# A change to a kernel

A Trainium2 kernel in raw Bass. Each change is traced through the code before it is run; then its result is given, and at the end why.

## The inputs

From the reference program:

~~~python
D_MODEL = 1024
BATCH = 1
SEQ = 1024
DEPTH = 2
DEC_BATCH = 8
DEC_SEQ = 4
PAST_LEN = 2048
PAGE_SIZE = 128
N_MIXERS = 2
N_MLA_LAYERS = (DEPTH + 1) // 2
N_RWKV_LAYERS = DEPTH // 2
N_META = 16
D_FF = 4 * D_MODEL
RMS_EPS = 1e-6
NEG_INF = -1e30
MLA_HEADS = 8
QK_NOPE = 128
QK_ROPE = 64
V_HEAD = 128
Q_LORA = 3 * D_MODEL // 8
KV_LORA = D_MODEL // 4
ROPE_THETA = 10000.0
ATTN_SCALE = (QK_NOPE + QK_ROPE) ** -0.5
Q_BLOCK = 128
RWKV_HEAD = 64
RWKV_HEADS = D_MODEL // RWKV_HEAD
DECAY_LORA = 64
AAA_LORA = 64
GATE_LORA = 128
GN_EPS = 64e-5
kernel_name = 'mla_rwkv7_hybrid_step'
~~~

The reference program's inputs, by name, type and shape:

~~~text
x_prompt: float32 [1, 1024, 1024]
x_sample: float32 [8, 4, 1024]
cache_kv_latent: float32 [1, 160, 128, 256]
cache_k_rope: float32 [1, 160, 128, 64]
state_wkv: float32 [1, 8, 16, 64, 64]
state_shift: float32 [1, 8, 1024]
page_table: int32 [8, 16]
meta_tokens: float32 [16, 1024]
norm_mix: float32 [2, 1024]
norm_ffn: float32 [2, 1024]
norm_final: float32 [1024]
mla_w_qkv_a: float32 [1, 1024, 704]
mla_q_a_norm: float32 [1, 384]
mla_kv_a_norm: float32 [1, 256]
mla_w_q_b: float32 [1, 384, 1536]
mla_w_kv_b: float32 [1, 256, 2048]
mla_w_o: float32 [1, 1024, 1024]
rwkv_mu: float32 [1, 6, 1024]
rwkv_w_r: float32 [1, 1024, 1024]
rwkv_w_k: float32 [1, 1024, 1024]
rwkv_w_v: float32 [1, 1024, 1024]
rwkv_w_o: float32 [1, 1024, 1024]
rwkv_decay_w0: float32 [1, 1024]
rwkv_decay_w1: float32 [1, 1024, 64]
rwkv_decay_w2: float32 [1, 64, 1024]
rwkv_a_w0: float32 [1, 1024]
rwkv_a_w1: float32 [1, 1024, 64]
rwkv_a_w2: float32 [1, 64, 1024]
rwkv_g_w1: float32 [1, 1024, 128]
rwkv_g_w2: float32 [1, 128, 1024]
rwkv_k_k: float32 [1, 1024]
rwkv_k_a: float32 [1, 1024]
rwkv_r_k: float32 [1, 16, 64]
rwkv_ln_w: float32 [1, 1024]
rwkv_ln_b: float32 [1, 1024]
ffn_w_up: float32 [2, 1024, 4096]
ffn_w_down: float32 [2, 4096, 1024]
~~~

## The kernel

This version passes the check below. Parts that the changes do not touch are left out, as marked.

~~~python
from contextlib import ExitStack
import concourse.bass as bass
from concourse import mybir
F32 = mybir.dt.float32
F32R = mybir.dt.float32r
I32 = mybir.dt.int32
ALU = mybir.AluOpType
ACT = mybir.ActivationFunctionType
AX = mybir.AxisListType.X
P = 128
D = 1024
KT = D // P
# ... lines 13 to 19 left out
TAIL = T - 8 * P
# ... lines 21 to 100 left out
    def __init__(self, sem, n=0):
        self.sem, self.n, self.i, self.step, self.start = sem, n, None, 0, 0
# ... lines 103 to 111 left out
    def add(self, ins, by=1):
# ... lines 113 to 119 left out
        self.eng, self.banks, self.filled, self.drained = eng, banks, Tally(filled), drained
    def bank(self, free=False, ahead=0):
        n = self.filled.n + ahead
        if n >= len(self.banks) and not free:
            self.eng.wait_ge(self.drained, self.filled.value(len(self.banks) - 1 - ahead))
        return self.banks[n % len(self.banks)]
    def done(self, ins):
        self.filled.add(ins)
    def wait_drained(self, back=0):
        self.eng.wait_ge(self.drained, self.filled.value(back))
class Beat:
    def __init__(self, sem, per=1, base=0):
        self.sem, self.per, self.base, self.tally = sem, per, base, None
    def wait(self, eng, chunk, n=None):
# ... lines 134 to 139 left out
        self.eng, self.banks, self.filled, self.drained = eng, banks, filled, Tally(drained)
    def bank(self):
        self.eng.wait_ge(self.filled, self.drained.value(-1))
        return self.banks[self.drained.n % len(self.banks)]
# ... lines 144 to 146 left out
    def do(self, ins, tally=None):
        self.last = self.order if tally is None else tally
        self.last.add(ins)
    def settle(self):
        self.eng.wait_ge(self.last.sem, self.last.value())
def program(nc, A, O):
    ctx = ExitStack()
    with ctx:
# ... lines 155 to 158 left out
        bank = ctx.enter_context(nc.psum_tensor("bank", [P, 8, 512], F32))
# ... lines 160 to 164 left out
        hT = sb("hT", [P, KT, T])
# ... lines 166 to 180 left out
        def tiles_of(layer, at):
# ... lines 182 to 193 left out
            u_hi, u_lo = [[exact(f"{part}{layer}_{p}", first, 4, PIECES[p][1]) for p, first in enumerate(at[part])] for part in ("u_hi", "u_lo")]
# ... lines 195 to 236 left out
        def tab(name, rows=P):
# ... lines 238 to 243 left out
        token_rows = [c_in(D) for _ in range(8)]
# ... lines 245 to 260 left out
        scale_diag = [of_tokens(w) for _, w in PIECES]
# ... lines 262 to 290 left out
        cT = [n4(3, 512) for _ in range(2)]
# ... lines 292 to 297 left out
        past = [m3(NPG, KVL + ROPE) for _ in range(3)]
# ... lines 299 to 305 left out
        class Feed:
            def __init__(self, at, tiles):
# ... lines 308 to 315 left out
                self.wlo32 = [{name: tile(at[w][2 * n + 1], 4, P) for n, (name, _) in enumerate(SEVEN)} for w in ("w", "w_2")]
                self.raw = tile(at["raw"], KT, FG)
                self.halves = [tile(at[raw], 4, 2, 2 * P) for raw in ("raw", "raw_2")]
                self.t32 = [{name: tile(at["t_lo"][s][n], 2, TS) for n, (_, name) in enumerate(SEVEN)} for s in range(2)]
# ... lines 320 to 325 left out
                self.first_sums = {"S3": t1[:, :, TS:TS + P], "S1": t1[:, :, TS + P:TS + 2 * P]} if at is FEED_AT[0] else {}
# ... lines 327 to 329 left out
                self.raw_u = [tile(first, 4, w) for first, (_, w) in zip(at["u_lo"], PIECES)]
# ... lines 331 to 337 left out
        def raw_block(f, name, half=None):
# ... lines 339 to 353 left out
        w_raw = [g(KT, 256) for _ in range(2)]
        g(2 * KT * 256)
        w_mu = g(KT, P)
        stage = [g(NT * 256) for _ in range(2)]
# ... lines 358 to 363 left out
        AR = [zx(8, 2, P)]
        Bt, Kt, rate = [zx(8, P) for _ in range(3)]
# ... lines 366 to 370 left out
        rc, kc, sw, pinc, pinv, cum, kk, kx = [q(8, P) for _ in range(8)]
# ... lines 372 to 377 left out
        X4, XW6 = q(512), q(512)
        w_gate = q(D)
        assert q.at <= BASE - KT * FG - KT * T
        lnw, lnb = q(D), q(D)
# ... lines 382 to 385 left out
        TT, low_a, low_x, XD, XD32, XE32 = q(512), q(256), q(256), q(512), q(256), q(256)
        assert q.at - values_at >= 2 * D and q.at <= w_lo_at + KT * 256
        Sm, S = q(8, P), q(8, P)
# ... lines 389 to 393 left out
        Btok = q(D)
# ... lines 395 to 399 left out
        Ktok = q(D)
# ... lines 401 to 408 left out
        MA = [ma_0, hx[:, 2048:4096]]
        RR, NR = hx[:, 4096:5120], hx[:, 5120:7168]
        W4 = hx[:, 7168:8192]
# ... lines 412 to 424 left out
        def mix(name, rows=P):
# ... lines 426 to 456 left out
        mark = {}
        in_s, rows_s, zero_s = sem("tables_loaded"), sem("rows_loaded"), sem("zeroed")
# ... lines 459 to 468 left out
        page_s = [[sem(f"pages_loaded{i}_{n}") for n in range(4)] for i in range(3)]
# ... lines 470 to 473 left out
        def by_layer(s, per, total, first=0):
            return [Beat(s, per, layer * total + first) for layer in range(2)]
# ... lines 476 to 508 left out
        coef_b, y_b, zt_b = Beat(sem("bonus_factors")), Beat(sem("outputs_ready")), Beat(sem("z_turned"))
# ... lines 510 to 516 left out
        ka_b, e32_b, x4_b, x5_b, xt_b, kf_b = [Beat(sem("key_factor_rest"))] + [Beat(sem(n), k) for n, k in (("blocks_of_32", 2), ("spread_16", 2), ("spread_32", 2), ("spread_turned", 2), ("key_factors", 1))]
# ... lines 518 to 544 left out
        def _(pe):
# ... lines 546 to 550 left out
            def mm(out, lhsT, rhs, first, last, group=False):
                return pe.matmul(out, lhsT, rhs, start=first, stop=last, skip_group_check=group)
            def apart(semaphore, value):
                pe.wait_ge(semaphore, value)
                pe.sem_inc(narrow_s, 1)
            def turn(out, src, rows):
                return pe.transpose(out, src, ident[0:rows, 0:rows])
# ... lines 558 to 571 left out
            def sums_at(layer, q, ks, b):
                if q < 3 or ks == (0, 4):
                    folded(f"squares{layer}_{q}")
# ... lines 575 to 610 left out
            def turn_tiles(tiles):
                for t in tiles:
                    w = P if t < 8 else TAIL
                    pe.wait_ge(tile_s[t], 32 if t == 0 else 16 if t < 3 else 48 if t < 6 else 64)
                    for half, ring in enumerate((ra, rv)):
                        b = ring.bank()
                        for k in range(4):
                            ins = turn(b[:, k * w:(k + 1) * w], token_rows[t][0:w, (4 * half + k) * P:(4 * half + k + 1) * P], w)
# ... lines 619 to 669 left out
            for k in range(KT):
                ins = turn(b[:, k * NROW:(k + 1) * NROW], rows_in[0:NROW, k * P:(k + 1) * P], NROW)
# ... lines 672 to 704 left out
            def latent_tiles(tiles):
                for t in tiles:
                    w = QT if t < NQ else ND
                    b = ra.bank()
                    for k in range(2):
                        turn(b[0:w, k * P:(k + 1) * P], ckv[:, k, t * QT:t * QT + w], P)
                    ra.done(turn(b[0:w, KVL:KVL + ROPE], kfull[0:ROPE, t * QT:t * QT + w], ROPE))
# ... lines 712 to 744 left out
            def project(hh, p, when):
# ... lines 746 to 748 left out
                mark["projected"][when, hh, p] = rv.filled.n
            def two_heads(last):
                when = "last" if last else "loop"
                for hh in range(2):
                    b = ra.bank()
                    for k in range(2):
                        ins = turn(b[:, k * P:(k + 1) * P], wkv[:, k, hh * 256:hh * 256 + NOPE], P)
# ... lines 756 to 785 left out
                    def turn_probs(n_):
# ... lines 787 to 789 left out
                        for j in range(0, q + 1, 4):
                            n = min(4, q + 1 - j)
                            b = ra.bank()
                            for t in range(n):
                                ins = turn(b[0:QT, t * QT:(t + 1) * QT], probs[n_ % 3][0:QT, (j + t) * QT:(j + t + 1) * QT], QT)
# ... lines 795 to 805 left out
                    for n in range(NQ + 3):
                        if n < NQ:
                            scores(Q_ORDER[n])
                        elif hh == 0:
                            project(1, n - NQ, when)
                        elif not last:
                            if n == NQ:
                                raw_queries()
                            elif n == NQ + 1:
                                rotated(1)
                                project(0, 0, when)
                            else:
                                project(0, 1, when)
                                project(0, 2, when)
# ... lines 820 to 852 left out
            def turn_pages(n, piece):
# ... lines 854 to 856 left out
                for k, d in enumerate(depth):
                    b = ra.bank()
                    for g in range(4):
                        ins = turn(b[0:d, g * P:(g + 1) * P], past[par][:, 4 * piece + g, k * P:k * P + d], P)
# ... lines 861 to 880 left out
            def turn_probs(n):
                pe.wait_ge(exp_s, prob_t.n + n + 1)
                b = ra.bank()
                for piece in range(4):
                    ins = turn(b[:, piece * P:(piece + 1) * P], sd[n % 2][:, piece * P:(piece + 1) * P], P)
                ra.done(ins)
                b = ra.bank()
                ra.done(turn(b[0:ND, 0:ND], sd[n % 2][0:ND, 512:512 + ND], ND))
# ... lines 889 to 1096 left out
            for half in range(2):
                b = ra.bank()
                for k in range(4):
                    ins = turn(b[0:9, k * P:(k + 1) * P], nT[:, 4 * half + k, NP - 1:T:DS], P)
# ... lines 1101 to 1118 left out
            def key_sums(c, w):
                sq_b.wait(pe, c)
                rv.done(sums_by_head(rv.bank(), w))
# ... lines 1122 to 1140 left out
            def before_half(c, ar, d):
                b_b.wait(pe, c)
                on_halves(Bt, range(4 * d, 4 * d + 4), lambda rows, ct: ar[rows, ct, 0, :], P)
# ... lines 1144 to 1186 left out
            def first_chunk(blk, p):
# ... lines 1188 to 1191 left out
                if (blk, p) == (2, 0):
                    key_sums(0, P)
# ... lines 1194 to 1199 left out
            mark["chunks_a"], mark["chunks_v"] = ra.filled.n, rv.filled.n
            def turn_b_k(c, w):
                bk_b.wait(pe, c)
                for src in (Bt, Kt):
                    for half in range(2):
                        b = ra.bank()
# ... lines 1206 to 1211 stand in the diff
            def turn_bonus(w, summed_at):
                apart(a_drained, ra.filled.value(ra.filled.n - summed_at))
                b = ra.bank(free=ra.filled.n - summed_at <= 3)
                ra.done(turn(b[0:w, 0:P], bonus_rows[:, 0:w], P))
            def keep_busy(ring):
                b = ring.bank()
                mm(b[:, 0:2 * P], ident, table[:, 0:2 * P], True, True)
# ... lines 1219 to 1223 left out
            def turn_z(c, w, out):
                z_b.wait(pe, c)
                for half in range(2):
                    b = ra.bank()
                    for k in range(4):
                        ct = 4 * half + k
                        ins = turn(b[:, k * w:(k + 1) * w], out[0:w, ct * P:(ct + 1) * P], w)
# ... lines 1231 to 1242 left out
            def before_half_tail(ar, d):
                b_b.wait(pe, 8)
                tail_halves(Bt, range(4 * d, 4 * d + 4), lambda rows, ct: ar[rows, ct, 0:1, 0:TAIL], 1)
            def b_with_r(d, ar):
                on_halves(Bt, range(4 * d, 4 * d + 4), lambda rows, ct: ar[rows, ct, 1, :], P)
            def k_with_both(d, n, ar):
                on_halves(Kt, range(4 * d + 2 * n, 4 * d + 2 * n + 2),
                          lambda rows, ct: ar[rows, ct, :, :].rearrange("p a w -> p (a w)"), 2 * P)
            def narrow(ring, drained):
                apart(ring.drained, ring.filled.value(min(ring.filled.n - drained, 3)))
# ... lines 1253 to 1258 stand in the diff
                for j in range(8):
                    for rows, cols in diagonal(8 * d + j):
                        ins = mm(b[rows, j * 64:(j + 1) * 64], ma[rows, cols], X4[rows, j * 64:(j + 1) * 64], True, True)
                rv.done(ins)
                w4_at = rv.filled.n
                filler()
                if d == 1:
                    keep_busy(rv)
                b = narrow(rv, w4_at)
                for j in range(8):
                    h = 8 * d + j
                    for rows, _ in diagonal(h):
                        ins = mm(b[rows, j * 32:(j + 1) * 32], W4[rows, j * 64:(j + 1) * 64], XD[rows, h * 32:(h + 1) * 32], True, True)
                rv.done(ins)
            def level_32(c, d, ma, filler):
                apart(x5_b.sem, c * x5_b.per + d + 1)
                b = narrow(ra, ra.filled.n - 3)
                for j in range(8):
                    for rows, cols in diagonal(8 * d + j):
                        ins = mm(b[rows, j * 64:(j + 1) * 64], ma[rows, cols], X5[rows, j * 64:(j + 1) * 64], True, True)
                ra.done(ins)
                w5_at = ra.filled.n
                filler()
                xt_b.wait(pe, c, d + 1)
                keep_busy(ra)
                b = narrow(ra, w5_at)
                for j in range(8):
                    for rows, cols in diagonal(j):
                        ins = mm(b[rows, j * 64:(j + 1) * 64], W5[rows, j * 64:(j + 1) * 64], XT[rows, cols], True, True)
                ra.done(ins)
            def level_64(d, ma, fillers):
                crossed_at = ra.filled.n
                fillers[2]()
                keep_busy(ra)
                b = narrow(ra, crossed_at)
                for j in range(8):
                    ins = turn(b[0:64, j * 64:(j + 1) * 64], XT[0:64, j * P:j * P + 64], 64)
                ra.done(ins)
                turned_at = ra.filled.n
                fillers[0]()
                keep_busy(ra)
                b = narrow(ra, turned_at)
                for j in range(8):
                    h = 8 * d + j
                    ins = mm(b[64:P, j * 64:(j + 1) * 64], ma[0:64, h * P + 64:(h + 1) * P], XW6[0:64, j * 64:(j + 1) * 64], True, True)
                ra.done(ins)
                w6_at = ra.filled.n
                fillers[1]()
                b = narrow(ra, w6_at)
                for j in range(8):
                    ins = mm(b[0:64, j * 64:(j + 1) * 64], XW6[64:P, j * 64:(j + 1) * 64], XT[64:P, j * P + 64:(j + 1) * P], True, True)
                ra.done(ins)
            def chunk(c, par, nth, finish=True, prepare=True, wn=P):
                ar, v, ma = AR[par], vt[par], MA[par]
                def first_sums(d):
                    s_b.wait(pe, c)
                    b = ra.bank()
                    for k in range(4):
                        mm(b[:, k * P:(k + 1) * P], ar[:, 4 * d + k, 0, :], Sm[:, 4 * d + k, :], k == 0, False, True)
                    for j in range(8):
                        h = 8 * d + j
                        ins = mm(b[:, j * RN:(j + 1) * RN], NR[:, j * 2 * P:j * 2 * P + P],
                                 v[:, h * RN:(h + 1) * RN], False, j == 7, True)
                    ra.done(ins)
                def finals(d, taken, stated):
                    keep_busy(ra)
# ... lines 1325 to 1334 left out
                    for k in range(4):
                        ct = 4 * d + k
                        mm(b[:, k * P:(k + 1) * P], Btok[:, ct * P:(ct + 1) * P], SA[:, k * P:(k + 1) * P], True, False)
                        ins = mm(b[:, k * P:(k + 1) * P], Ktok[:, ct * P:(ct + 1) * P], v[:, ct * P:(ct + 1) * P], False, True)
# ... lines 1339 to 1345 left out
                        mm(b[:, j * RN:(j + 1) * RN], RR[:, j * P:(j + 1) * P], SA[:, j * RN:(j + 1) * RN], False, False, True)
                        ins = mm(b[:, j * RN:(j + 1) * RN], NR[:, j * 2 * P + P:j * 2 * P + 2 * P], v[:, h * RN:(h + 1) * RN],
                                 False, j == 7, True)
                    ra.done(ins)
                def nothing():
                    pass
                def when(flag, f):
# ... lines 1353 to 1369 stand in the diff
                k_with_both(1, 1, ar)
                level_16(c, 1, ma, nothing)
                if finish:
                    gates(c - 1, P)
                else:
                    for _ in range(4):
                        keep_busy(ra)
                def before(d):
                    if wn == TAIL:
# ... lines 1379 to 1381 left out
                level_32(c, 1, ma, when(prepare, lambda: before(0)))
                level_64(1, ma, [nothing, lambda: first_sums(1), when(prepare, lambda: before(1))])
                finals(1, when(finish, lambda: turn_z(c - 1, P, Y[1 - par])), nothing)
            chunk(0, 0, 0, finish=False)
# ... lines 1386 to 1388 left out
            chunk(7, 1, 3, wn=TAIL)
# ... lines 1390 to 1395 left out
            tail_halves(Bt, range(8), lambda rows, ct: ar[rows, ct, 1:2, 0:w], 1)
            bk_b.wait(pe, c)
            for d in range(2):
                tail_halves(Kt, range(4 * d, 4 * d + 4), lambda rows, ct: ar[rows, ct, :, 0:w], 2)
            mark["tail_masked"] = rv.filled.n
            bonus_sums(c, w)
            bonus_at = ra.filled.n
            turn_b_k(c, w)
            mark["tail_tokens"] = ra.filled.n
            turn_bonus(w, bonus_at)
            def turn_state(state):
                b = ra.bank()
                for m in range(4):
                    ins = turn(b[:, m * P:(m + 1) * P], state[:, 2 * m:2 * m + 2, :], P)
# ... lines 1410 to 1463 left out
            def change(n):
                b = rv.bank()
                for ct in range(8):
                    for z, rows in enumerate(halves_of):
                        cols = slice((2 * ct + z) * RN, (2 * ct + z + 1) * RN)
                        out = b[rows, turned_at_ct(ct) * RN:(turned_at_ct(ct) + 1) * RN]
                        if n == 0:
                            mm(out, Btok[0:NMETA, cols], SA_tail[0:NMETA, cols], True, False)
                            ins = mm(out, Ktok[0:NMETA, cols], v[0:NMETA, cols], False, True)
# ... lines 1473 to 1510 left out
            def turn_out(t):
                w = P if t < 8 else TAIL
                for half, ring in enumerate((ra, rv)):
                    b = ring.bank()
                    for k in range(4):
                        ins = turn(b[0:w, k * P:(k + 1) * P], hT[:, 4 * half + k, t * P:t * P + w], P)
# ... lines 1517 to 1532 left out
        def _(sp):
# ... lines 1534 to 1783 left out
            load(lnb, A["rwkv_ln_b"][0].partition_broadcast(P), mixw_t)
# ... lines 1785 to 1825 left out
            by_sample(keys_4, 0, Btok)
            by_sample(keys_4, DS, Ktok)
# ... lines 1828 to 1837 left out
            for t in range(NT):
# ... lines 1839 to 1841 left out
                elif t < 8:
# ... lines 1843 to 1848 left out
        def _(pool):
# ... lines 1850 to 1858 left out
            pool.memset(token_sq, 1.0).then_inc(zero_s, 1)
            pool.memset(rows_in[0:NROW, :], 0.0).then_inc(zero_s, 1)
# ... lines 1861 to 1875 left out
            for _ in range(2):
                meet(pool, here)
            def feed(layer):
                f = space[layer]
                def sums(out, a, b, op):
                    return pool.tensor_tensor(out, a, b, op)
                def fourth(c, half, last_use):
# ... lines 1883 to 1885 left out
                    sums(shaped(lo32["S4"], half), raw_block(f, "A12", half), shaped(s2t, half), ALU.subtract).then_inc(sum_b[layer].sem, 1)
                    wh_b[layer].wait(pool, c, 7)
                    sum_b[layer].wait(pool, c, 4)
                    sums(lo["S4"][:, :, :], lo32["S4"], hi["S4"][:, :, :].bitcast(F32), ALU.subtract).then_inc(wl_b[layer].sem, 1)
                def prepared(c, half, last_use):
                    hi, lo, lo32 = weight_tiles(f, half)
                    def split(name, src, rounded, view=lambda t: t):
                        wh_b[layer].wait(pool, c, rounded)
                        sums(view(lo[name][:, :, :]), src, view(hi[name][:, :, :]).bitcast(F32), ALU.subtract).then_inc(wl_b[layer].sem, 1)
# ... lines 1895 to 1898 left out
                    sums(shaped(lo32["S3"], half), raw_block(f, "A11", half), raw_block(f, "A21", half), ALU.subtract).then_inc(sum_b[layer].sem, 1)
# ... lines 1900 to 1902 left out
                    sums(shaped(lo32["S1"], half), raw_block(f, "A21", half), raw_block(f, "A22", half), ALU.add).then_inc(sum_b[layer].sem, 1)
                    sum_b[layer].wait(pool, c, 2)
                    sums(shaped(s2t, half), shaped(lo32["S1"], half), raw_block(f, "A11", half), ALU.subtract).then_inc(sum_b[layer].sem, 1)
# ... lines 1906 to 1917 left out
                def fold_quarter(q, ks=(0, KT)):
                    fold(f"squares{layer}_{q}", f.sq_of[q][ks], ks[1])
                def first_sums():
                    raw_loaded(pool, 0, 0, None, "A11")
                    sums(f.first_sums["S3"], raw_block(f, "A11"), raw_block(f, "A21"), ALU.subtract).then_inc(sum_b[0].sem, 1)
                    raw_loaded(pool, 0, 0, None, "A22")
                    sums(f.first_sums["S1"], raw_block(f, "A21"), raw_block(f, "A22"), ALU.add).then_inc(sum_b[0].sem, 1)
                    sum_b[0].wait(pool, 0, 2)
                    sums(s2t, f.first_sums["S1"], raw_block(f, "A11"), ALU.subtract).then_inc(sum_b[0].sem, 1)
                def first_splits():
                    hi, lo, _ = weight_tiles(f, None)
                    order = ["A11", "S3", "S2", "S1", "A12", "A22"]
                    for name in ("A11", "S2", "S3", "S1", "A12", "A22"):
                        src = s2t if name == "S2" else f.first_sums[name] if name in f.first_sums else raw_block(f, name)
                        wh_b[0].wait(pool, 0, order.index(name) + 1)
                        sums(lo[name][:, :, :], src, hi[name][:, :, :].bitcast(F32), ALU.subtract).then_inc(wl_b[0].sem, 1)
# ... lines 1934 to 1938 left out
                else:
                    first_sums()
# ... lines 1941 to 1995 left out
            def bonus(c, w):
                bk_b.wait(pool, c)
                lane.do(pool.tensor_tensor(kx[:, :, 0:w], kx[:, :, 0:w], rc[:, :, 0:w], ALU.mult))
                lane.settle()
                lane.do(pool.tensor_tensor(kx[:, :, 0:w], kx[:, :, 0:w], wide(R_RK, w), ALU.mult), bonus_b.tally)
            def bonus_terms(c, par, w, out):
                coef_b.wait(pool, c)
# ... lines 2003 to 2016 stand in the diff
                zt_b.wait(pool, c)
                pool.dma_start(z_d[:, :, bass.ds(c * P, P)], zbuf).then_inc(z_out.sem, 16)
            def chunk(c, par, finish=True, prepare=True, wn=P):
                if finish:
                    low_b.wait(pool, c)
                    bonus(c, P)
                if prepare:
                    scale_keys(c + 1, wn)
                if finish:
                    y_b.wait(pool, c - 1)
                    bonus_terms(c - 1, 1 - par, P, vt[1 - par])
                if finish:
                    group_norm(c - 1, P, Y[1 - par], vt[1 - par])
                if wn == TAIL:
                    sums_before(c + 1, wn)
                    pool.memset(XT_tail, 0.0).then_inc(zero_s, 1)
                if prepare:
                    decay_r(c + 1, 1 - par, wn)
                if wn == TAIL:
                    bonus(c + 1, wn)
                if finish:
                    store_z(c - 1)
            split_weights(0)
            for n in range(12):
# ... lines 2041 to 2046 left out
                if n == 11:
                    bonus(0, P)
# ... lines 2049 to 2055 left out
            ins.then_inc(zero_s, 1)
            chunk(0, 0, finish=False)
# ... lines 2058 to 2060 left out
            chunk(7, 1, wn=TAIL)
# ... lines 2062 to 2081 left out
        def _(act):
# ... lines 2083 to 2086 left out
            def take(dst, rows, cols, view=None):
                b = ring.bank()[0:rows, 0:cols]
                lane.do(act.copy(dst, b if view is None else view(b)), ring.drained)
# ... lines 2090 to 2101 left out
            def take_tiles(tiles):
                for t in tiles:
                    w = P if t < 8 else TAIL
                    take(hT[:, 0:4, t * P:t * P + w], P, 4 * w, lambda b: b.rearrange("p (k w) -> p k w", k=4))
# ... lines 2106 to 2129 left out
            def scales_out(p):
                at, w = PIECES[p]
                take(std[:, at:at + w], P, w)
# ... lines 2133 to 2143 left out
            act.wait_ge(zero_s, 2)
# ... lines 2145 to 2190 left out
            for t in range(4):
                take(ctok[0:QT, t, :], QT, KVL + ROPE)
            latent_deviations(3, 2)
            for t in range(4, NQ + 1):
                w = QT if t < NQ else ND
                take(ctok[0:w, t, :] if t < NQ else ctok_new[0:w, :], w, KVL + ROPE)
            meet(act, here)
            exp_t, qpe_t = Tally(exp_s), Tally(turned_s)
            def round_projected(hh, p, when, i=0):
                at, w = PIECES[p]
                for n, dst in ((mark["projected"][when, hh, p] - 1, q_hi), (mark["projected"][when, hh, p], k_hi)):
# ... lines 2202 to 2209 left out
            def two_heads(i, last):
                when, at = ("last", 0) if last else ("loop", i)
                for hh in range(2):
                    take(wukT, P, 2 * P)
# ... lines 2214 to 2219 left out
                    def turn(n_):
                        q = Q_ORDER[n_]
                        for j in range(0, q + 1, 4):
                            n = min(4, q + 1 - j)
                            take(pT[n_ // 2 % 2][0:QT, j:j + n, q % 2, :], QT, n * QT, lambda b: b.rearrange("p (j w) -> p j w", j=n))
                    for n, q in enumerate(Q_ORDER):
                        if n in ROWS_AT:
                            first = 4 * ROWS_AT.index(n)
                            rows = min(4, NQ - first)
                            take(vtok[0:QT, first * VH:(first + rows) * VH], QT, rows * VH)
                        if n == 3:
                            take_sample_queries()
                        if n >= 2:
                            turn(n - 2)
# ... lines 2234 to 2237 left out
                    if hh == 0:
                        round_projected(1, 0, when, at)
                    turn(NQ - 2)
                    if hh == 0:
                        round_projected(1, 1, when, at)
                    elif not last:
                        round_rotated()
                        round_projected(0, 0, when, at)
                    turn(NQ - 1)
                    if hh == 0:
                        round_projected(1, 2, when, at)
                    elif not last:
                        round_projected(0, 1, when, at)
                        round_projected(0, 2, when, at)
                    act.wait_ge(out_s, out_n)
                    low = min(Q_ORDER[NQ - 2:])
                    take(oT[:, bass.ds(i * 2 + hh, 1), low * QT:(low + 2) * QT], P, 2 * QT, lambda b: b.rearrange("p (a w) -> p a w", a=1))
# ... lines 2255 to 2267 left out
            def pages_out(piece):
                for k, d in enumerate((P, P, ROPE)):
                    take(cT[piece % 2][0:d, k, :], d, 512)
# ... lines 2271 to 2277 left out
            def probs_out():
                take(pTd[:, :, :], P, 512, lambda b: b.rearrange("p (n r) -> p n r", n=4))
                take(pTn[0:ND, :], ND, ND)
            def outputs_out(n):
                take(olT[:, :, :, n, :], P, 2 * ND, lambda b: b.rearrange("p (k h q) -> p k h q", k=2, h=H))
# ... lines 2283 to 2298 left out
            def feed(layer):
# ... lines 2300 to 2318 left out
                def round_weights(c, name, last_use, half=None):
                    hi, lo, lo32 = weight_tiles(f, half)
                    i = [n for n, _ in SEVEN].index(name)
# ... lines 2322 to 2326 left out
                    else:
                        sum_b[layer].wait(act, c, summed)
                        src = s2t if name == "S2" else lo32[name]
                        if layer == 0 and isinstance(c, int) and c == 0 and name in f.first_sums:
                            src = f.first_sums[name]
# ... lines 2332 to 2531 left out
            for half in range(2):
                take(shift_out[:, half * 512:(half + 1) * 512], 9, 512)
# ... lines 2534 to 2567 left out
            def diagonals(c, ma):
                m_b.wait(act, c)
                for i in range(4):
                    rows = slice(32 * i, 32 * i + 32)
                    act.activation(DD[rows, :].rearrange("p (h w) -> p h w", h=RH),
                                   ma[rows, :].rearrange("p (h w) -> p h w", h=RH)[:, :, 32 * i:32 * i + 32], ACT.Copy, scale=-1.0)
# ... lines 2574 to 2579 left out
            def spread_tail():
                low_b.wait(act, 8)
                act.wait_ge(zero_s, 4)
                act.copy(heads(XT_tail, TAIL, RH)[0:32, :, 0:32], heads(XD, 32, RH)[0:32])
                act.copy(heads(XT_tail, TAIL, RH)[32:TAIL, :, 32:TAIL], heads(XD, 32, RH)[32:TAIL, :, 0:16])
                act.drain().then_inc(xt_tail_s, 1)
            def tokens(w):
# ... lines 2587 to 2592 stand in the diff
                take(coef[par][0:w, 0:RH].rearrange("p (j g z) -> p g j z", j=2, g=4), w, P,
                     lambda b: b.rearrange("p (g n) -> p g n", g=4)[:, :, 0:4].rearrange("p g (j z) -> p g j z", j=2))
                signal(act.drain(), coef_b)
            def quadrants(dst, w, src):
                for i in range(4):
                    rows = slice(32 * i, 32 * i + 32)
                    at = 32 * i % w
# ... lines 2600 to 2608 left out
            def spread_16(c, d):
                low_b.wait(act, c)
                if not isinstance(c, int) or c > 0 or d > 0:
                    e32_b.wait(act, c, d)
                signal(pair_blocks(X4, XE[:, d * 256:(d + 1) * 256]), x4_b)
            def spread_32(c, d):
                e32_b.wait(act, c, d + 1)
                signal(pair_blocks(X5[:, 0:512], XE32), x5_b)
                signal(quadrants(XT, P, XD32), xt_b)
            def take_w_32():
                b = ring.bank()
                for rows in (32, 96):
                    ins = act.activation(heads(W5[:, 0:512], 64)[rows:rows + 32, :, 0:32], heads(b[:, :], 64)[rows:rows + 32, :, 0:32], ACT.Copy, scale=-1.0)
                lane.do(ins, ring.drained)
            def take_x_32():
                b = ring.bank()
                for rows in (0, 64):
                    ins = act.copy(heads(XT, P)[rows:rows + 32, :, rows + 32:rows + 64], heads(b[:, :], 64)[rows:rows + 32, :, 32:64])
                lane.do(ins, ring.drained)
            def take_turned():
                take(XW6[0:64, :], 64, 512)
            def take_w_64():
                b = ring.bank()
                lane.do(act.activation(XW6[64:P, :], b[64:P, :], ACT.Copy, scale=-1.0), ring.drained)
# ... lines 2633 to 2653 left out
            def take_z(dst, w):
                for half in range(2):
                    take(dst[:, 4 * half:4 * half + 4, :], P, 4 * w, lambda b: b.rearrange("p (k w) -> p k w", k=4))
            def z_to_store(c):
                if not isinstance(c, int) or c > 0:
                    z_out.wait(act, c - 1)
# ... lines 2660 to 2684 stand in the diff
                    both_rates(c + 1, wn)
                spread_16(c, 1)
                if prepare:
                    decays(c + 1, wn, wn == TAIL)
                take(Y[par][:, 0:512], P, 512)
                if wn == TAIL:
                    decays_before(c + 1, wn)
                if prepare:
                    key_factors(c + 1, wn)
                spread_32(c, 1)
                take_w_32()
                take_x_32()
                take_turned()
                if wn == TAIL:
                    diagonals_tail()
                elif prepare:
                    diagonals(c + 1, MA[1 - par])
                take_w_64()
                take(P1, P, 512)
                take_x_64()
# ... lines 2705 to 2716 stand in the diff
                    lora_columns(0, P)
                    both_rates(0, P)
                if (n, p) == (9, 1):
                    square_keys(0, P)
                if (n, p) == (9, 2):
                    decays(0, P)
# ... lines 2723 to 2728 left out
            for n in range(12):
# ... lines 2730 to 2735 left out
                for p, (at, w) in enumerate(PIECES):
                    if m == 2:
                        for tiles in [(3 * p, 3 * p + 1), (3 * p + 2,)] if p < 2 else [(6, 7), (8,)]:
                            rows = P if tiles[0] < 8 else TAIL
                            take(stage[par][0:rows, tiles[0] * 256:(tiles[-1] + 1) * 256], rows, 256 * len(tiles))
                    else:
                        for m_ in range(2):
                            take(stage[par][:, m_ * T + at:m_ * T + at + w], P, w)
# ... lines 2744 to 2752 left out
                if n == 3:
                    for p, (at, w) in enumerate(PIECES):
                        b = ring.bank()
                        lane.do(act.activation(gate[:, at:at + w], b[:, 0:w], ACT.Sigmoid), ring.drained)
                        if p > 0:
                            round_mixed(1, p - 1)
                    round_mixed(1, 2)
            meet(act, here)
            act.wait_ge(blank_s, 1)
            spread_16(0, 0)
            for par in range(2):
                act.wait_ge(stg_s[par], staged_n)
            chunk(0, 0, finish=False)
            for c in range(1, 7):
                chunk(c, c % 2)
            chunk(7, 1, wn=TAIL)
            gate_columns(7, P)
            bonus_out(TAIL)
            tokens(TAIL)
            bonus_factors(0, TAIL)
            squares(7, P, Y[1])
            for n in STATE_ORDER:
                take(states[n], P, 512, lambda b: b.rearrange("p (k n) -> p k n", n=RN))
# ... lines 2776 to 2778 left out
            for half in range(2):
                take(FT[:, 4 * half:4 * half + 4], P, 8 * TAIL, lambda b: b.rearrange("p (k a t) -> p k a t", k=4, a=2))
            take_z(zT[:, :, 7 * P:8 * P], P)
            signal(act.drain(), zt_b)
            for dst in (P1_tail, SA_tail, Y[0]):
                for half in range(2):
                    (negated if dst is SA_tail else take)(dst[0:TAIL, half * 512:(half + 1) * 512], TAIL, 512)
            signal(act.drain(), y_b)
            def new_out(n):
                take(state_0 if n == 0 else states[n - 1], P, 512, lambda b: b.rearrange("p (k n) -> p k n", n=RN))
# ... lines 2789 to 2813 left out
        def _(dve):
# ... lines 2815 to 2818 left out
            def take(dst, rows, cols, view=None):
                b = ring.bank()[0:rows, 0:cols]
                lane.do(dve.tensor_copy(dst, b if view is None else view(b)), ring.drained)
# ... lines 2822 to 2841 left out
            def take_tiles(tiles):
                for t in tiles:
                    w = P if t < 8 else TAIL
                    take(hT[:, 4:8, t * P:t * P + w], P, 4 * w, lambda b: b.rearrange("p (k w) -> p k w", k=4))
            take_tiles(range(0, 3))
            take(prm[:, :, :], P, KT * NROW, lambda b: b.rearrange("p (k r) -> p k r", k=KT))
# ... lines 2848 to 2927 left out
            def take_raw_queries():
                for at, w in PIECES:
                    take(qraw[:, at:at + w], P, w)
# ... lines 2931 to 2948 left out
            def two_heads(i, last):
                for hh in range(2):
# ... lines 2951 to 2977 left out
                    for n in range(NQ + 3):
# ... lines 2979 to 2984 left out
                        elif n >= NQ and not last:
                            if n == NQ:
                                take_raw_queries()
                            elif n == NQ + 1:
# ... lines 2989 to 2995 left out
                        if 4 <= n < NQ + 2 and n % 2 == 0:
# ... lines 2997 to 2999 left out
                            take(oT[:, bass.ds(i * 2 + hh, 1), low * QT:(low + 2) * QT], P, 2 * QT,
# ... lines 3001 to 3024 left out
            def scores_out(n):
                st = dstat[:, n % 2]
                take(sd[n % 2][:, 0:512], P, 512)
# ... lines 3028 to 3065 left out
            for h in range(H):
                take(oT[:, h, NP:T], P, ND)
# ... lines 3068 to 3384 left out
            def sums(c, w, last=False):
                t = slice(0, w)
                sw_b.wait(dve, c)
                if last:
                    for k in range(8):
                        ins = dve.tensor_tensor_scan(cum[:, k, t], mix("tail_restart"), sw[:, k, t], 0.0, ALU.mult, ALU.add)
                    signal(ins, cum_b)
                    lane.settle()
                else:
                    lane.do(dve.tensor_tensor_scan(flat(cum, P), mix("restart"), flat(sw, P), 0.0, ALU.mult, ALU.add))
                    lane.settle()
                    lane.do(dve.tensor_copy(mid[:, 0:8].unsqueeze(2), cum[:, :, 63:64]))
                    lane.settle()
                    signal(dve.tensor_tensor(cum[:, :, t], cum[:, :, t], mid[:, 0:8].unsqueeze(2).broadcast_to([P, 8, w]),
                                             ALU.subtract), cum_b)
# ... lines 3400 to 3418 left out
            def b_keys(c, w):
# ... lines 3420 to 3425 left out
                signal(dve.tensor_tensor(Bt[:, :, t], kk[:, :, t], pinv[:, :, t], ALU.mult), b_b)
            def k_keys(c, w):
# ... lines 3428 to 3431 left out
                signal(dve.tensor_tensor(Kt[:, :, t], kx[:, :, t], pinv[:, :, t], ALU.mult), bk_b)
# ... lines 3433 to 3442 left out
            def before_keys(c, ma):
                for d in range(2):
                    masked(ma[:, d * 1024:(d + 1) * 1024], 4, mix("below"), P)
# ... lines 3446 to 3461 left out
            def level_16(d):
                b = ring.bank()
                lane.do(dve.tensor_tensor(heads(W4[:, 0:512], 64), heads(b[:, :], 64),
                                          mix("siblings_16").unsqueeze(1).broadcast_to([P, 8, 64]), ALU.mult), ring.drained)
            def blocks_32(c, d):
                b = ring.bank()
                lane.do(dve.tensor_tensor(XD32, XD[:, d * 256:(d + 1) * 256], b[:, 0:256], ALU.add), ring.drained)
                lane.settle()
                signal(dve.transpose(heads(XE32, 32), heads(XD32, 32)), e32_b)
            def low_inverses(c):
# ... lines 3472 to 3523 left out
                lane.do(dve.transpose(XD.rearrange("p (h z r) -> p r h z", h=RH, z=2), flat_t))
# ... lines 3525 to 3562 left out
            def new_summed(d):
                cts = slice(4 * d, 4 * d + 4)
                new = P1.rearrange("p (k w) -> p k w", k=4)
                lane.settle()
                tt(new, new, Sm[:, cts, :], ALU.add)
                lane.settle()
# ... lines 3569 to 3586 stand in the diff
                    clamp(c + 1, wn)
                if finish:
                    variances(c - 1, P)
                if prepare:
                    inverse_norms(c + 1, wn)
                if finish:
                    scale_outputs(c - 1, P, Y[1 - par])
                new_taken()
                new_summed(0)
                if prepare:
                    normed_keys(c + 1, wn)
                    sums(c + 1, wn, wn == TAIL)
# ... lines 3599 to 3601 left out
                level_16(1)
                if prepare:
                    a_keys(c + 1, 1 - par, wn)
                blocks_32(c, 1)
                if prepare:
                    b_keys(c + 1, wn)
                if finish:
                    gated(c - 1, P, Y[1 - par])
                if wn == TAIL:
                    before_keys_tail()
                elif prepare:
                    before_keys(c + 1, MA[1 - par])
                if prepare:
                    k_keys(c + 1, wn)
                if prepare:
                    low_inverses(c + 1)
                new_taken()
                if wn == TAIL:
# ... lines 3620 to 3628 left out
            sums(0, P)
# ... lines 3630 to 3642 left out
            for t in (X4, XT):
                lane.do(dve.memset(t, 0.0))
            dve.drain().then_inc(blank_s, 1)
            chunk(0, 0, finish=False)
            for c in range(1, 7):
                chunk(c, c % 2)
            chunk(7, 1, wn=TAIL)
# ... lines 3650 to 3657 left out
            for at, n in GATES:
                take(gates_tail[:, at:at + n], TAIL, n)
# ... lines 3660 to 3762 left out
    half = ROPE // 2
# ... lines 3764 to 3767 left out
def kernel(**inputs):
# ... lines 3769 to 3772 left out
    arrays, ins, outs = {}, {}, {}
# ... lines 3774 to 3778 left out
        ins[name] = nc.dram_tensor("in_" + name, a.shape, mybir.dt.from_np(a.dtype), kind="ExternalInput").ap()
# ... lines 3780 to 3783 left out
    return tuple(r.results[0]["out_" + name] for name, _ in _OUTS)
~~~

## The check

Each version is built for the chip and then run in the instruction-level simulator with its race detector on. The run must end, and the outputs must be finite and agree with the reference within bounds. A version can fail by a data race, a semaphore race, a deadlock, NaN or inf, wrong values, a read of memory that it has not written, or a refusal by the build. The simulator fills memory that was never written with NaN and refuses most reads of bytes that still belong to an earlier tile.

## Change 1, to the kernel above

~~~diff
--- before.py
+++ after.py
@@ -1206,6 +1206,12 @@
                         for k in range(4):
                             ins = turn(b[0:w, k * P:(k + 1) * P], src[:, 4 * half + k, 0:w], P)
                         ra.done(ins)
+            def turn_keys(src):
+                for half in range(2):
+                    b = ra.bank()
+                    for k in range(4):
+                        ins = turn(b[0:P, k * P:(k + 1) * P], src[:, 4 * half + k, 0:P], P)
+                    ra.done(ins)
             def bonus_sums(c, w):
                 bonus_b.wait(pe, c)
                 ra.done(sums_by_head(ra.bank(), w))
@@ -1253,6 +1259,21 @@
                 return ring.bank(free=True)
             def diagonal(h):
                 return [(slice(z * 64, (z + 1) * 64), slice(h * P + z * 64, h * P + (z + 1) * 64)) for z in range(2)]
+            def crossed_16(c, d, ma):
+                apart(x4_b.sem, c * x4_b.per + d + 1)
+                b = narrow(rv, rv.filled.n - 3)
+                for j in range(8):
+                    for rows, cols in diagonal(8 * d + j):
+                        ins = mm(b[rows, j * 64:(j + 1) * 64], ma[rows, cols], X4[rows, j * 64:(j + 1) * 64], True, True)
+                rv.done(ins)
+                return rv.filled.n
+            def joined_16(d, crossed_at):
+                b = narrow(rv, crossed_at)
+                for j in range(8):
+                    h = 8 * d + j
+                    for rows, _ in diagonal(h):
+                        ins = mm(b[rows, j * 32:(j + 1) * 32], W4[rows, j * 64:(j + 1) * 64], XD[rows, h * 32:(h + 1) * 32], True, True)
+                rv.done(ins)
             def level_16(c, d, ma, filler):
                 apart(x4_b.sem, c * x4_b.per + d + 1)
                 b = narrow(rv, rv.filled.n - 3)
@@ -1353,17 +1374,23 @@
                     return f if flag else nothing
                 r_b.wait(pe, c)
                 b_with_r(0, ar)
+                crossed_at = crossed_16(c, 0, ma)
                 bk_b.wait(pe, c)
                 k_with_both(0, 0, ar)
+                joined_16(0, crossed_at)
                 k_with_both(0, 1, ar)
-                level_16(c, 0, ma, lambda: turn_b_k(c, P))
-                bonus_sums(c, P)
-                bonus_at = ra.filled.n
-                for _ in range(2):
-                    keep_busy(ra)
-                level_32(c, 0, ma, lambda: turn_bonus(P, bonus_at))
+                keep_busy(ra)
+                level_32(c, 0, ma, lambda: turn_keys(Bt))
                 v_in[par].wait(pe, nth)
-                level_64(0, ma, [when(prepare, lambda: key_sums(c + 1, wn)), lambda: first_sums(0), nothing])
+                def bonus():
+                    bonus_sums(c, P)
+                    mark["bonus_at"] = ra.filled.n
+                def sums():
+                    if prepare:
+                        key_sums(c + 1, wn)
+                    first_sums(0)
+                    turn_bonus(P, mark["bonus_at"])
+                level_64(0, ma, [bonus, sums, lambda: turn_keys(Kt)])
                 finals(0, when(prepare, lambda: rates(c + 1, wn, 0)), when(prepare, lambda: (rates(c + 1, wn, 1), key_scales(c + 1, wn))))
                 b_with_r(1, ar)
                 k_with_both(1, 0, ar)
@@ -2003,14 +2030,14 @@
                 lane.do(pool.tensor_tensor(out[0:w, :].rearrange("p (h n) -> p h n", n=RN),
                                            vt[par][0:w].rearrange("p (h n) -> p h n", n=RN),
                                            coef[par][0:w, 0:RH].unsqueeze(2).broadcast_to([w, RH, RN]), ALU.mult))
+                lane.settle()
+                lane.do(pool.tensor_tensor(out[0:w, :], out[0:w, :], lnb[0:w, :], ALU.add))
             def sums_before(c, w):
                 cum_b.wait(pool, c)
                 lane.do(pool.tensor_tensor(sw[:, :, 0:w], cum[:, :, 0:w], sw[:, :, 0:w], ALU.subtract), cumx_b.tally)
             def group_norm(c, w, out, terms):
                 scaled_b.wait(pool, c)
                 lane.do(pool.tensor_tensor(out[0:w, :], out[0:w, :], lnw[0:w, :], ALU.mult))
-                lane.settle()
-                lane.do(pool.tensor_tensor(out[0:w, :], out[0:w, :], lnb[0:w, :], ALU.add))
                 lane.settle()
                 lane.do(pool.tensor_tensor(out[0:w, :], out[0:w, :], terms[0:w, :], ALU.add), gn_b.tally)
             def store_z(c):
@@ -2587,6 +2614,9 @@
                 for dst in (Btok, Ktok):
                     for half in range(2):
                         take(dst[0:w, half * 512:(half + 1) * 512], w, 512)
+            def keys_out(dst):
+                for half in range(2):
+                    take(dst[:, half * 512:(half + 1) * 512], P, 512)
             def bonus_out(w):
                 take(bonus_rows[:, 0:w], P, w)
             def bonus_factors(par, w):
@@ -2660,25 +2690,26 @@
                 take_z(zbuf, P)
                 signal(act.drain(), zt_b)
             def chunk(c, par, finish=True, prepare=True, wn=P):
+                spread_32(c, 0)
+                take_w_32()
                 if prepare:
                     lora_columns(c + 1, wn)
-                tokens(P)
+                keys_out(Btok)
+                take_x_32()
+                keys_out(Ktok)
+                take_turned()
                 bonus_out(P)
-                spread_32(c, 0)
-                take_w_32()
-                bonus_factors(par, P)
                 if prepare:
                     square_keys(c + 1, wn)
-                take_x_32()
+                take_w_64()
                 if finish:
                     squares(c - 1, P, Y[1 - par])
-                take_turned()
-                take_w_64()
                 if prepare:
                     norms(c + 1, wn)
                 if finish:
                     deviations(c - 1, P)
                 take(P1, P, 512)
+                bonus_factors(par, P)
                 take_x_64()
                 negated(SA, P, 512)
                 if prepare:
@@ -2705,12 +2736,12 @@
                 negated(SA, P, 512)
                 if finish:
                     z_to_store(c - 1)
+                if wn != TAIL and prepare:
+                    spread_16(c + 1, 0)
                 take(Y[par][:, 512:1024], P, 512)
                 signal(act.drain(), y_b)
                 if wn == TAIL:
                     spread_tail()
-                elif prepare:
-                    spread_16(c + 1, 0)
             def first_chunk(n, p):
                 if (n, p) == (8, 2):
                     act.wait_ge(xm_s, mixed_before("v") + 3)
@@ -3569,18 +3600,17 @@
                 tt(S[:, cts, :], new, dend[:, 4 * d:4 * d + 4].unsqueeze(2).broadcast_to([P, 4, P]), ALU.mult)
             def chunk(c, par, finish=True, prepare=True, wn=P):
                 b_with_r()
+                level_16(0)
                 k_with_both(0)
+                blocks_32(c, 0)
                 k_with_both(1)
                 if finish:
                     y_b.wait(dve, c - 1)
-                level_16(0)
-                if finish:
                     new_summed(1)
                     lane.settle()
                 if isinstance(c, int) and c == 0:
                     dve.wait_ge(zero_s, 3)
                 scale_state()
-                blocks_32(c, 0)
                 if finish:
                     centre(c - 1, P, Y[1 - par])
                 if prepare:
~~~

### Trace

1. The hunks, in order.
   - PE gains `turn_keys(src)`: two ra banks of transposes from Bt or Kt.
   - PE gains `crossed_16` and `joined_16`, the two halves of `level_16`, on rv.
   - PE `chunk` is reordered. The split level 16 is interleaved with `k_with_both(0, n)`. Bt turns move into `level_32(0)`. Kt turns, bonus sums and the bonus turn move into `level_64(0)`.
   - Pool adds lnb in `bonus_terms` instead of in `group_norm`.
   - Act gains `keys_out(dst)` and its `chunk` takes are reordered. `spread_16(c + 1, 0)` moves ahead of the last Y take.
   - DVE moves `level_16(0)` and `blocks_32(c, 0)` earlier, and `y_b.wait` joins `new_summed(1)`.

2. Does the ra order still match on both sides?
   - PE fills for d=0: W5 product (1), Bt (2), X32 product (1), Kt (2), turned (1), bonus sums (1), w6 (1), first sums (1), turned bonus (1), x64 (1). Total 12.
   - Act drains: `take_w_32`, `keys_out(Btok)` 2, `take_x_32`, `keys_out(Ktok)` 2, `take_turned`, `bonus_out`, `take_w_64`, `take(P1)`, `bonus_factors`, `take_x_64`. Total 12, each in the same place.
   - The old lists were 4 + 1 + W5 + bonus turn + X32 + turned + w6 + P1 + x64 = 12 on both sides. `lora_columns`, `squares`, `norms`, `deviations` and `square_keys` therefore consume no ra bank. The orders agree.

3. Does the rv order match?
   - PE: b_with_r(0), crossed, k(0,0), joined, k(0,1), key_sums.
   - DVE: `b_with_r()`, `level_16(0)`, `k_with_both(0)`, `blocks_32(c, 0)`, `k_with_both(1)`, with clamp later. Key sums stay the next rv fill after these. Agreed.

4. Do the `narrow` distances cover the operands?
   - `joined_16` reads W4. `narrow(rv, crossed_at)` waits value(min(filled - crossed_at, 3)), so everything older than the k fills is drained, W4 included. Capping at 3 only strengthens the wait.
   - Second half of `level_32`: two Bt fills stand since `w5_at`, so value(2) covers `take_w_32`.
   - `level_64`: after Kt, value(2) covers `take_x_32`. After the bonus sums, value(1) covers `take_turned`. After first_sums and the turned bonus, value(2) covers `take_w_64`.
   - Each `free=True` bank needs drained at least filled - 3 on the four-deep ring that the constants 3 imply. All distances are at most 3.

5. `turn_bonus(P, mark["bonus_at"])`: is `bonus_at` current, and is bonus_rows written?
   - `bonus()` is fillers[0] and sets the mark at trace time. `sums()` is fillers[1] and reads it afterwards.
   - The fills since are w6 and P1, so the distance is 2. value(2) includes `bonus_out`, and `free` is true with 2 <= 3. The read is covered.

6. Could `square_keys(c + 1)` overwrite what `bonus_sums(c)` still reads? `sums_by_head` takes only a bank and a width, so both sums seem to read one buffer.
   - Act runs `bonus_out(P)` before `square_keys`, and `bonus_out` waits for the bank that the bonus sums fill. The write follows the read.
   - PE runs key_sums after bonus_sums and after `sq_b.wait`. The hazard is closed even though bonus_sums moved later.

7. Is there a cycle around key sums?
   - PE fills turned, then bonus, then w6 once turned is drained, then waits sq_b.
   - Act reaches `square_keys` after `take_turned` and `bonus_out`, before `take_w_64`. Neither needs key sums.
   - `norms` comes after `take_w_64`. DVE clamp takes key_sums after scale_state and centre, which do not need them. first_sums waits s_b, given by scale_state, which needs y_b of c-1, earlier rv fills and, for c=0, `zero_s`. No cycle appears.

8. `crossed_16` now runs before `bk_b.wait`. Are ma, X4 and XD ready?
   - DVE writes ma in `before_keys(c)`, then XD in `low_inverses(c)`. Act's `spread_16(c, 0)` waits low_b, and PE waits x4_b at 2c + 1. The chain carries all three. Kt is read only after `bk_b.wait`.
   - Different row tiles must not write one PSUM bank x quadrant at once. The diagonal products put contraction rows 0-63 on output rows 0-63 and 64-127 on 64-127, so the quadrants differ, and each group has its own bank.

9. DVE `blocks_32(c, 0)` now precedes `y_b.wait`. It rewrites XD32 and XE32, last read by Act in `spread_32(c - 1, 1)`.
   - PE waited x5_b and xt_b of that block before its later fills, and DVE waits for those fills. The order is carried.
   - W4's last reader, the joined product of d=1, completed before the new rv fill that DVE waits on. The Trainium skill says matmuls complete in program order.
   - For c=0 there is no previous chunk, and `zero_s` is still waited before scale_state.

10. `spread_16(c + 1, 0)` before the Y take: does X4 still have a reader, and can it deadlock?
    - It waits low_b(c+1) and e32_b at 2(c+1). The latter means `blocks_32(c, 1)` took the joined bank, so crossed reads of X4 are done.
    - DVE's `low_inverses(c + 1)` precedes its final `new_taken`. Its masks come from `before(0)` in PE's `level_32(c, 1)` and `before(1)` in `level_64(1)`, ahead of the finals. The printed part needs no Y take. For c=7 `wn != TAIL` is false, so `spread_tail` remains.

11. Btok and Ktok: the last readers are the previous finals. Act writes after a later transpose fill, so those are complete. `finals(0)` reads both after x64, whose narrow wait of value(2) lies beyond the Kt takes. Bt and Kt are read again by `b_with_r(1)` and `k_with_both(1, ...)`, so the new turns are not their last readers.

12. Pool arithmetic: terms = v·coef, `lane.settle()`, then + lnb. `group_norm` computes out·lnw, settles, then adds terms. The sum is the same up to rounding. The settle after out·lnw covers the lnb addition too. All operands are SBUF, legal for Pool.
    - `bonus_terms` writes vt[1 - par] after y_b(c-1), as before. The wait for the lnb load and the tail's calls lie in omitted lines. The printed `group_norm` has no load wait of its own, so nothing was lost with the moved line.

13. `coef[par]` is written later than before, and `bonus_factors` still signals coef_b after a drain. The body of `squares`, whose place among the Act work changed, is omitted, so its scratch cannot be checked.

14. Weighing: ring orders, distances and buffer reuse all close. The riskiest new access is the late bonus_sums read against `square_keys`, closed by `bonus_out(P)` standing before `square_keys(c + 1, wn)`. Residual risk sits in omitted helpers. The forecast is a pass.

Verdict before the run: it passes the check (chance of passing: 83 in 100).

### Result

The version failed with a data race.

~~~text
RaceCondition: Single-core race (core 0)
WRITE(hT) without proper synchronization with prior op WRITE(hT) which is Pool instruction #428, but this WRITE is only synchronized with Pool instructions through #424.
Prior Instruction I-16552 :  PL Memset out=[dt.float32@hT_set+1024:[[8576, 128], [1, 512]]] mode=Const constant=0 
Current Instruction I-18984 : ACT Activation wait:S[blocks_of_32]>=1 out=[dt.float32@hT_set+1024:[[8576, 128], [64, 8], [1, 32]]] in=[dt.float32@arena_set+29664:[[42166, 128], [1, 256]], 0, dt.float32@table_set+1004:[[1006, 128], [1, 1]], 0] func=ActivationFunctionType.Identity 
~~~

## Trying a fix

The message names two unordered writes of 512 columns at `hT_set+1024`: Pool memset #428, and an Act write that waits for `blocks_of_32` >= 1. Act is known to be ordered only after Pool #424. A count of 1 and runs of 32 in blocks of 64 fit `spread_32(0, 0)`, whose `pair_blocks` fills `X5[:, 0:512]`; the memset is likely among those counted by the third `zero_s` increment, before Pool's `chunk(0, 0, finish=False)`. Act has no such wait of its own there. DVE formerly ran `dve.wait_ge(zero_s, 3)` before `blocks_32(c, 0)`, so `e32_b` carried it. The change moved `blocks_32` ahead of that wait; step 9 checked only `scale_state`. The wait must precede `blocks_32`, which also restores the order for the `take_w_32` that follows on Act.

~~~diff
--- before.py
+++ after.py
@@ -3603,4 +3603,6 @@
                 level_16(0)
                 k_with_both(0)
+                if isinstance(c, int) and c == 0:
+                    dve.wait_ge(zero_s, 3)
                 blocks_32(c, 0)
                 k_with_both(1)
@@ -3609,6 +3611,4 @@
                     new_summed(1)
                     lane.settle()
-                if isinstance(c, int) and c == 0:
-                    dve.wait_ge(zero_s, 3)
                 scale_state()
                 if finish:
~~~

With the wait first, the first `blocks_of_32` signal follows the third `zero_s` increment, so Act's write to X5 follows the memset, and `scale_state` remains behind the same wait. No count or buffer changes. Pool's memsets stand before its first chunk and should need none of the DVE work now placed behind the wait, so a deadlock is unlikely. The main risk is a fault in later chunks that this early stop hid, such as in the omitted `squares`. Chance of passing: 80 in 100.

The patched version passed the check.

The run confirms that the moved wait closes the race and that no second fault stood behind it in the simulator; nothing ran on a chip. It cures the fault. The DVE move of `blocks_32` stays, but in chunk 0 that step again waits for the zeroing. A wait for three `zero_s` increments inside `spread_32` should serve too, but it was not run. The line of memset #428 is left out, but since only this wait moved, the pass shows that the third increment orders it. That the bytes at `hT_set+1024` are X5 is read from the shapes and the wait, since the line that places X5 is left out. "Two unordered writes of 512 columns" is wrong: Act's `[64, 8], [1, 32]` writes 256 elements in each partition.

## Why change 1 failed

The rule that decides is the message's: a write must be synchronized with the prior write to the same bytes. Before the change the order was carried through DVE's program order. The Trainium skill's architecture page calls unsynced concurrent access to the same memory a real hazard. On a chip a late zero could erase the spread blocks; whether timing ever permits that was not run.

The trace in hindsight. Step 9 stopped short of the fault with a sentence that is true: "For c=0 there is no previous chunk, and `zero_s` is still waited before scale_state." It did not ask what else the wait had guarded while `blocks_32(c, 0)` stood behind it. It looked at reuse of XD32, XE32 and W4 but not at X5, which Act writes on the strength of `e32_b`.

The printed code pointed there. `spread_32` has only the `e32_b` wait. `take_w_32` fills only `[rows:rows + 32, :, 0:32]` of the W5 heads, and the matmuls read whole 64-column blocks, so the rest of W5 must be zeroed somewhere; W5 is not the buffer of the message, and its zeroing is not printed. The printed DVE memset before `blank_s` covers only `(X4, XT)`, which leaves Pool's `ins.then_inc(zero_s, 1)` as the candidate.

Step 14's "buffer reuse all close" fell with it, and so did its choice of the late `bonus_sums` read as the riskiest new access. The counts of 12 ra banks in step 2 and the `narrow` distances in step 4 stand on recount.

To carry over. When a signalling instruction is moved above a wait on its own engine, list every engine that waits for its semaphore and check whether their later reads and writes relied on that wait, above all for buffers zeroed once and then written in part.
